# A change to a kernel

A Trainium2 kernel in raw Bass. Each change is traced through the code before it is run; then its result is given, and at the end why.

## The inputs

From the reference program:

~~~python
D_MODEL = 1024
BATCH = 1
SEQ = 1024
DEPTH = 2
N_A = max(1, DEPTH // 2)
N_B = DEPTH - N_A
D_RNN = 1280
RNN_BLOCKS = 10
RNN_BW = D_RNN // RNN_BLOCKS
CONV_WIDTH = 4
LRU_C = 8.0
N_HEADS = 8
QK_NOPE = 128
QK_ROPE = 64
V_DIM = 128
KV_RANK = 256
Q_RANK = 384
ROPE_THETA = 10000.0
Q_BLOCK = 128
ATTN_SCALE = (QK_NOPE + QK_ROPE) ** -0.5
EPS = 1e-6
DA_HEADS = 8
DA_HEAD_DIM = 64
DA_WIDTH = DA_HEADS * 2 * DA_HEAD_DIM
SSD_WIDTH = D_MODEL
SSD_HEAD_DIM = 64
SSD_HEADS = SSD_WIDTH // SSD_HEAD_DIM
SSD_GROUPS = 2
SSD_STATE = 128
SSD_CONV = 4
SSD_CHUNK = 128
SSD_CONV_DIM = SSD_WIDTH + 2 * SSD_GROUPS * SSD_STATE
SW_HEADS = 16
SW_KV_HEADS = 2
SW_GQ = SW_HEADS // SW_KV_HEADS
SW_HEAD_DIM = 64
SW_WIDTH = SW_HEADS * SW_HEAD_DIM
SW_KV_WIDTH = SW_KV_HEADS * SW_HEAD_DIM
WINDOW = 128
EPS_2 = 1e-5
N_EVEN = (DEPTH + 1) // 2
N_ODD = DEPTH // 2
EVEN_IN = 4 * DA_WIDTH + SSD_WIDTH + SSD_CONV_DIM + SSD_HEADS
ODD_IN = 2 * SW_WIDTH + 2 * SW_KV_WIDTH
def setup_inputs(seed=0):
    out = dict(first_inputs(seed))
    for name, value in second_inputs(seed + 1).items():
        if name != "x":
            out[name + "_2"] = value
    return out
def setup_inputs(seed=0):
    import zlib
    import numpy as np
    out = dict(_drawn_inputs(seed))
    spreads = {}
    factors = {'norm_a': 4.263,
     'b_rg': 8.0,
     'b_ig': 8.0,
     'norm_kv': 8.0,
     'kv_norm': 8.0,
     'norm_b': 8.0,
     'q_norm': 8.0,
     'norm_a_2': 2.871,
     'conv_b_a_2': 3.682,
     'ssd_norm_a_2': 4.879,
     'lambda_q1_a_2': 4.699,
     'lambda_k1_a_2': 8.0,
     'subln_a_2': 8.0,
     'norm_c_2': 8.0,
     'b_in_c_2': 5.678,
     'final_norm_2': 22.661,
     'd_skip_a_2': 7.371,
     'sinks_c_2': 36.39}
    for name, (base, spread) in spreads.items():
        noise = np.random.default_rng([zlib.crc32(name.encode()), seed]).standard_normal(out[name].shape)
        drawn = base * np.exp(spread * noise) if base else spread * noise
        out[name] = __import__('jax').numpy.asarray(drawn.astype(out[name].dtype))
    for name, factor in factors.items():
        out[name] = (out[name] * factor).astype(out[name].dtype)
    return out
~~~

## The kernel

This version passes the check below. Parts that the changes do not touch are left out, as marked.

~~~python
from contextlib import ExitStack
import numpy as np
import concourse.bass as bass
from concourse import mybir
from concourse.alu_op_type import AluOpType as ALU
F32 = mybir.dt.float32
F32R = mybir.dt.float32r
ACT = mybir.ActivationFunctionType
AX = mybir.AxisListType
P = 128
S = 1024
HALF = 512
D = 1024
DT = D // P
QT = S // P
QG = 2 * P
RNN_TILES = 10
# ... lines 18 to 20 left out
DA_SCALE = 64.0 ** -0.5
# ... lines 22 to 25 left out
EPS1, EPS2 = 1e-6, 1e-5
BIG = 1e30
# ... lines 28 to 34 left out
VEC, _at = {}, 0
for _n, _w in VEC_LAYOUT:
    VEC[_n] = _at
    _at += _w
VECS = _at
# ... lines 40 to 45 left out
ROWS = _at
class Core:
# ... lines 48 to 51 left out
    def sem(self, name):
        return self.ctx.enter_context(self.nc.semaphore(name))
    def sems(self, prefix, names):
        s = {n: self.nc.alloc_semaphore(name=f"{prefix}_{n}") for n in names.split()}
        self.stage_sems += s.values()
        return s
# ... lines 58 to 61 left out
class Link:
    def __init__(self, eng, sem, per=0, b=0):
        self.eng, self.sem, self.base, self.n = eng, sem, per * b, 0
    def __call__(self, ins):
        self.n += 1
        ins.then_inc(self.sem, 1)
        self.eng.wait_ge(self.sem, self.base + self.n)
def bank(ap, n):
    return ap[:, n * HALF:(n + 1) * HALF]
def as_f32(ap):
    return ap.bitcast(F32)
class Tile:
    def __init__(self, j0, h, per, i):
        self.slot = (j0 + h) % 2
        self.before = (j0 + h) // 2 + (per // 2) * i
        self.first = isinstance(self.before, int) and self.before == 0
# ... lines 78 to 83 left out
def split_hi(act, k, t, width=DT * P):
    act.wait_ge(k.w_loaded[t.slot], t.before * 16 + 16)
    if not t.first:
        act.wait_ge(k.tile_done[t.slot], t.before)
    act.activation(k.w_hi_sb[:, t.slot, 0:width], k.w_raw[:, t.slot, 0:width],
                   ACT.Copy).then_inc(k.w_hi[t.slot], 1)
def split_lo(dve, k, t, width=DT * P):
    dve.wait_ge(k.w_hi[t.slot], t.before + 1)
    dve.tensor_tensor(k.w_lo_sb[:, t.slot, 0:width], k.w_raw[:, t.slot, 0:width],
                      as_f32(k.w_hi_sb[:, t.slot, 0:width]), ALU.subtract).then_inc(k.w_lo[t.slot], 1)
# ... lines 94 to 97 left out
def wait_tile(pe, k, t):
    pe.wait_ge(k.w_lo[t.slot], t.before + 1)
    if not t.first:
        pe.wait_ge(k.acc_free[t.slot], t.before)
def multiply_part(pe, k, t, acc, kt, kts, wk0=0, x0=0):
# ... lines 103 to 107 left out
def multiply(pe, k, t, acc, kts, wk0=0, x0=0, operand=None):
    for kt in range(kts):
        if operand is not None:
            pe.wait_ge(operand[0], operand[1] + kt + 1)
        mm = multiply_part(pe, k, t, acc, kt, kts, wk0, x0)
    return mm
STATS = "ss v sd chain diag rb"
def stats_pe_sum(pe, k, s, b, ss, inv, squares_sum=None):
    sq = k.stat_sq if squares_sum is None else squares_sum
    if "sq" in s:
        pe.wait_ge(s["sq"], b + 1)
    for t in range(QT):
        mm = pe.matmul(ss[:, t:t + 1], sq[:, t * P:(t + 1) * P], k.inv_col[:, inv:inv + 1],
                       start=True, stop=True)
    mm.then_inc(s["ss"], 1)
def stats_pe_spread(pe, k, s, b, rb):
    pe.wait_ge(s["diag"], b * QT + QT)
    for n in range(2):
        mm = pe.matmul(bank(rb, n), k.ones[:, :], bank(k.stat_diag, n), start=True, stop=True)
    mm.then_inc(s["rb"], 1)
def stats_act(act, k, s, b):
    act.wait_ge(s["v"], b + 1)
    act.activation(k.stat[:, 1, :], k.stat[:, 0, :], ACT.Sqrt).then_inc(s["sd"], 1)
def stats_dve(dve, k, s, b, ss, eps):
    v, sd, r, u = (k.stat[:, n, :] for n in range(4))
    dve.wait_ge(s["ss"], b + 1)
    dve.tensor_scalar(v, ss[:, 0:QT], eps, None, ALU.add).then_inc(s["v"], 1)
    link = Link(dve, s["chain"], 5, b)
# ... lines 136 to 139 left out
    link(dve.tensor_scalar(u, u, -0.5, 1.5, ALU.mult, ALU.add))
    link(dve.tensor_tensor(r, r, u, ALU.mult))
# ... lines 142 to 178 stand in the diff
                link(dve.tensor_reduce(k.small[:, n:n + 1], stage[:, 0:64], AX.X, ALU.add))
# ... lines 180 to 219 stand in the diff
    s = k.sems(prefix, STATS + " scaled hi lo sum")
# ... lines 221 to 227 stand in the diff
                              ALU.subtract).then_inc(s["lo"], 1)
        @block.tensor
        def _(pe):
            if stats:
                stats_pe_sum(pe, k, s, 0, ss, inv)
                stats_pe_spread(pe, k, s, 0, rb)
            if product is not None:
                t = Tile(k.tile, 0, 2, 0)
                wait_tile(pe, k, t)
                multiply(pe, k, t, product, tiles, operand=(s["lo"], 0)).then_inc(k.tile_done[t.slot], 1)
        @block.gpsimd
        def _(pool):
            for d in range(tiles if squared else 0):
                pool.wait_ge(s["hi"], d + 1)
                pool.wait_ge(s["sum"], d + 1)
                pool.tensor_tensor(k.stat_sq[:, :], k.stat_sq[:, :], tmp[:, d % 2, :], ALU.add).then_inc(s["sum"], 1)
        @block.scalar
        def _(act):
            if stats:
                stats_act(act, k, s, 0)
            for d in range(tiles if squared else 0):
                act.wait_ge(s["scaled"], d + 1)
                if d >= 2:
                    act.wait_ge(s["sum"], d)
                act.activation(tmp[:, d % 2, :], src[:, d, :], ACT.Square).then_inc(s["hi"], 1)
            for d in range(tiles if not in_place else 0):
                act.wait_ge(s["scaled"], d + 1)
                act.activation(k.xh[:, x0 + d, :], tmp[:, d % 2, :], ACT.Copy).then_inc(s["hi"], 1)
        @block.vector
        def _(dve):
# ... lines 258 to 262 left out
            for d in range(tiles):
# ... lines 264 to 266 left out
                dve.scalar_tensor_tensor(out=out, in0=src[:, d, :],
                                         scalar=k.vec[:, VEC[gain] + d:VEC[gain] + d + 1], in1=rb,
                                         op0=ALU.mult, op1=ALU.mult).then_inc(s["scaled"], 1)
                if not in_place and d >= 1:
                    low(dve, d - 1)
            if not in_place:
                low(dve, tiles - 1)
def project_scratch(k, prefix, y0, kts, with_squares):
    nc = k.nc
    j0, iters = k.tile, DT // 2
    k.tile += DT
    s = k.sems(prefix, "in0 in1 in2 in3 hi lo one sum")
# ... lines 279 to 285 stand in the diff
                sp.dma_start(raw[:, d, :], k.y_dram[y0 + d]).then_inc(s[f"in{d}"], 16)
            for d in range(4, kts):
                sp.wait_ge(s["lo"], d - 3)
                sp.dma_start(raw[:, d % 4, :], k.y_dram[y0 + d]).then_inc(s[f"in{d % 4}"], 16)
            with sp.Fori(0, iters) as i:
                for h in range(2):
                    load_ahead(sp, k, j0, h, 2, i)
        def out_tile(pe, i, h, operand=None):
            t = Tile(j0, h, 2, i)
            wait_tile(pe, k, t)
            multiply(pe, k, t, k.acc[:, t.slot, :], kts, operand=operand).then_inc(k.tile_done[t.slot], 1)
        @block.tensor
        def _(pe):
            out_tile(pe, 0, 0, (s["lo"], 0))
            out_tile(pe, 0, 1)
            with pe.Fori(1, iters) as i:
                for h in range(2):
                    out_tile(pe, i, h)
# ... lines 304 to 318 left out
        def _(dve):
# ... lines 320 to 323 left out
            with dve.Fori(0, iters) as i:
                for h in range(2):
# ... lines 326 to 329 left out
                    dve.tensor_tensor(r, k.acc[:, t.slot, :], r, ALU.add).then_inc(k.acc_free[t.slot], 1)
        @block.gpsimd
        def _(pool):
            if with_squares:
                pool.memset(k.stat_sq[:, :], 0.0).then_inc(s["sum"], 1)
                with pool.Fori(0, iters) as i:
                    for h in range(2):
                        pool.wait_ge(s["one"], 2 * i + h + 1)
                        pool.wait_ge(s["sum"], 2 * i + h + 1)
                        pool.tensor_tensor(k.stat_sq[:, :], k.stat_sq[:, :], sq[:, h, :],
                                           ALU.add).then_inc(s["sum"], 1)
def project_long(k, prefix, y0, kts):
    nc = k.nc
    j0, iters, extra, per = k.tile, DT // 2, kts - DT, 4
    k.tile += 2 * DT
    s = k.sems(prefix, "in0 in1 in2 in3 hi lo sum")
    with ExitStack() as c:
# ... lines 347 to 353 stand in the diff
        def tiles(i, o):
            return Tile(j0, 2 * o, per, i), Tile(j0, 2 * o + 1, per, i)
        def resid_tile(i, o):
            return k.resid[:, bass.ds(2 * i + o, 1), :].rearrange("p a s -> p (a s)")
        @block.sync
        def _(sp):
            for d in range(kts):
                if d >= 4:
                    sp.wait_ge(s["lo"], d - 3)
                sp.dma_start(raw[:, d % 4, :], k.y_dram[y0 + d]).then_inc(s[f"in{d % 4}"], 16)
            with sp.Fori(0, iters) as i:
                for h in range(per):
                    load_ahead(sp, k, j0, h, per, i)
        @block.tensor
        def _(pe):
            def output(i, o, begun):
                one, two = tiles(i, o)
# ... lines 371 to 394 left out
        def _(act):
# ... lines 396 to 398 left out
            with act.Fori(0, iters) as i:
                for o in range(2):
                    one, two = tiles(i, o)
# ... lines 402 to 407 left out
        def _(dve):
            for d in range(kts):
                dve.wait_ge(s["hi"], d + 1)
                dve.tensor_tensor(low[d], raw[:, d % 4, :], as_f32(high[d]), ALU.subtract).then_inc(s["lo"], 1)
            with dve.Fori(0, iters) as i:
                for o in range(2):
                    one, two = tiles(i, o)
# ... lines 415 to 420 left out
        def _(pool):
            pool.memset(k.stat_sq[:, :], 0.0).then_inc(s["sum"], 1)
            with pool.Fori(0, iters) as i:
                for o in range(2):
                    one, two = tiles(i, o)
                    pool.wait_ge(k.acc_free[one.slot], one.before + 1)
                    pool.wait_ge(s["sum"], 2 * i + o + 1)
                    pool.tensor_tensor(k.stat_sq[:, :], k.stat_sq[:, :], sq[:, o, :], ALU.add).then_inc(s["sum"], 1)
SERIES = [1 / 15, 1 / 13, 1 / 11, 1 / 9, 1 / 7, 1 / 5, 1 / 3]
def softplus_front(link, dve, x, neg, mag):
    link(dve.tensor_scalar(neg, x, -1.0, None, ALU.mult))
    return dve.tensor_tensor(mag, x, neg, ALU.max)
def softplus_back(link, dve, x, e, u, w, p, out):
    link(dve.tensor_scalar(u, e, 2.0, None, ALU.add))
    link(dve.reciprocal(w, u))
    link(dve.tensor_tensor(u, e, w, ALU.mult))
    link(dve.tensor_tensor(w, u, u, ALU.mult))
    link(dve.tensor_scalar(p, w, 1 / 17, None, ALU.mult))
    for c in SERIES:
        link(dve.scalar_tensor_tensor(out=p, in0=p, scalar=c, in1=w, op0=ALU.add, op1=ALU.mult))
# ... lines 441 to 481 stand in the diff
        def _(sp):
            with sp.Fori(0, iters) as i:
                for q in range(2):
                    for h in range(3):
                        load_ahead(sp, k, j0, 3 * q + h, per, i)
                    b = 2 * i + q
                    sp.wait_ge(s["y"], b + 1)
                    sp.dma_start(k.y_dram[bass.ds(b, 1)].rearrange("a p c -> (a p) c"), y[:, :]
                                 ).then_inc(s["stored"], 16)
            sp.wait_ge(s["stored"], 16 * RNN_TILES)
        @block.tensor
        def _(pe):
            def two(i, begun=0):
                for q in range(2):
# ... lines 496 to 502 left out
                    pe.wait_ge(s["xcl"], b + 1)
                    pe.wait_ge(s["thi"], b)
                    for g, out in ((0, k.acc[:, t_.slot, :]), (1, k.aux[:, 0, :])):
                        w = slice(g * P, g * P + P)
                        for n in range(2):
                            mm = three_passes(pe, bank(out, n), k.w_hi_sb[:, t_.slot, w],
                                              k.w_lo_sb[:, t_.slot, w], bank(xch, n), bank(xcl, n),
                                              True, True)
                    mm.then_inc(k.tile_done[t_.slot], 1)
            two(0, 1)
            with pe.Fori(1, iters) as i:
# ... lines 514 to 519 stand in the diff
                    tx, tgate, tr, tnext = (Tile(j0, 3 * q + h, per, i) for h in range(4))
                    split_hi(act, k, tgate)
                    act.wait_ge(k.tile_done[tx.slot], tx.before + 1)
                    act.wait_ge(s["bi"], b)
                    act.activation(u[:, 3:S + 3], k.acc[:, tx.slot, :], ACT.Copy)
                    act.activation(xc[:, :], k.acc[:, tx.slot, :], ACT.Identity, scale=col("conv_w", 30 + b),
                                   bias=col("conv_b", b)).then_inc(k.acc_free[tx.slot], 1)
                    act.wait_ge(s["taps"], 3 * b + 3)
                    act.activation(xch[:, :], xc[:, :], ACT.Copy).then_inc(s["xch"], 1)
                    split_hi(act, k, tr, 2 * P)
                    act.wait_ge(k.tile_done[tgate.slot], tgate.before + 1)
                    act.activation(tg[:, :], k.acc[:, tgate.slot, :], ACT.Tanh, scale=0.5).then_inc(s["tg"], 1)
# ... lines 532 to 535 left out
                    act.activation(thi[:, :], k.aux[:, 0, :], ACT.Tanh, scale=0.5,
                                   bias=col("b_ig", b)).then_inc(s["thi"], 1)
                    act.wait_ge(k.acc_free[tr.slot], tr.before + 1)
                    act.wait_ge(s["scan"], b)
                    act.activation(a[:, :], thr[:, :], ACT.Exp, scale=k.decay[:, 0, bass.ds(b, 1)],
                                   bias=k.decay[:, 0, bass.ds(b, 1)]).then_inc(s["a"], 1)
                    act.activation(t[:, :], thr[:, :], ACT.Tanh, scale=k.decay[:, 1, bass.ds(b, 1)],
                                   bias=k.decay[:, 1, bass.ds(b, 1)]).then_inc(s["t"], 1)
                    act.wait_ge(s["a"], b + 1)
                    act.activation(a2[:, :], a[:, :], ACT.Square).then_inc(s["a2"], 1)
                    act.wait_ge(s["v"], b + 1)
                    act.activation(a2[:, :], t[:, :], ACT.Sqrt).then_inc(s["root"], 1)
        @block.vector
# ... lines 549 to 554 stand in the diff
                    tx, tgate, tr, tnext = (Tile(j0, 3 * q + h, per, i) for h in range(4))
                    split_lo(dve, k, tgate)
                    dve.wait_ge(k.acc_free[tx.slot], tx.before + 1)
                    link = Link(dve, s["taps"], 3, b)
# ... lines 559 to 562 left out
                    dve.wait_ge(s["xch"], b + 1)
                    dve.tensor_tensor(xcl[:, :], xc[:, :], as_f32(xch[:, :]), ALU.subtract).then_inc(s["xcl"], 1)
# ... lines 565 to 581 left out
                    dve.tensor_tensor_scan(y[:, :], a[:, :], bi[:, :], 0.0, ALU.mult, ALU.add).then_inc(s["scan"], 1)
# ... lines 583 to 594 left out
def latent_attention(k, tables):
    nc = k.nc
    with ExitStack() as outer:
# ... lines 598 to 601 left out
        with ExitStack() as mid:
            ckv = mid.enter_context(nc.sbuf_tensor("mla_ckv", [P, KV_KT, S], F32))
            cq = mid.enter_context(nc.sbuf_tensor("mla_cq", [P, Q_KT, S], F32))
            normalise(k, "norm_kv", k.resid, DT, 0, "norm_kv", EPS1, 0,
                      product=k.acc[:, k.tile % 2, :])
            mla_keys(k, ckv, ka, kb, rope, t12, tables)
            normalise(k, "norm_b", k.resid, DT, 0, "norm_b", EPS1, 0,
                      product=k.acc[:, k.tile % 2, :], stats=False)
# ... lines 610 to 619 left out
def mla_keys(k, ckv, ka, kb, rope, t12, tables):
    nc = k.nc
# ... lines 622 to 628 stand in the diff
            for h in range(3):
                load_ahead(sp, k, j0, h, 2, 0)
        @block.tensor
        def _(pe):
            for h in range(1, 3):
                t = Tile(j0, h, 2, 0)
                wait_tile(pe, k, t)
                multiply(pe, k, t, k.acc[:, t.slot, :], DT).then_inc(k.tile_done[t.slot], 1)
# ... lines 637 to 649 left out
        def _(dve):
# ... lines 651 to 657 left out
            dve.tensor_tensor(t12[:, 0, :], t12[:, 0, :], t12[:, 1, :], ALU.add).then_inc(s["rot"], 1)
            dve.wait_ge(s["kah"], 1)
            for half in range(2):
                dve.tensor_tensor(kb[64 * half:64 * half + 64, :], t12[:, 0, :], as_f32(ka[0:64, :]), ALU.subtract
                                  ).then_inc(s["kbl"], 1)
def mla_queries(k, cq):
# ... lines 664 to 670 stand in the diff
                load_ahead(sp, k, j0, h, 2, 0)
        @block.tensor
        def _(pe):
            for h in range(1, Q_KT):
                t = Tile(j0, h, 2, 0)
                wait_tile(pe, k, t)
                multiply(pe, k, t, k.acc[:, t.slot, :], DT).then_inc(k.tile_done[t.slot], 1)
        @block.scalar
        def _(act):
            for h in range(Q_KT):
                t = Tile(j0, h, 2, 0)
                split_hi(act, k, Tile(j0, h + 1, 2, 0))
                act.wait_ge(k.tile_done[t.slot], t.before + 1)
                act.activation(cq[:, h, :], k.acc[:, t.slot, :], ACT.Copy).then_inc(k.acc_free[t.slot], 1)
        @block.vector
        def _(dve):
            for h in range(Q_KT):
                split_lo(dve, k, Tile(j0, h + 1, 2, 0))
def mla_gates(k, ckv, cq):
# ... lines 690 to 692 left out
    s = k.sems("mlag", "tanh stored0 stored1 one sum " + STATS)
    with ExitStack() as c:
        tg = c.enter_context(nc.sbuf_tensor("mlag_tg", [P, S], F32))
# ... lines 696 to 702 stand in the diff
            return 2 * i + h if isinstance(i, int) else None
        def rounds(eng, tile):
# ... lines 705 to 711 left out
        def _(sp):
            def tile(i, h):
                load_ahead(sp, k, j0, h, 2, i)
                t = Tile(j0, h, 2, i)
                sp.wait_ge(k.acc_free[t.slot], t.before + 1)
                sp.dma_start(k.g_dram[bass.ds(2 * i + h, 1)].rearrange("a p c -> (a p) c"), g[:, h, :]
                             ).then_inc(s[f"stored{h}"], 16)
            rounds(sp, tile)
            for h in range(2):
                sp.wait_ge(s[f"stored{h}"], 16 * iters)
# ... lines 722 to 738 left out
        def _(pool):
            for n in range(len(squared)):
                total = k.stat_sq if n < KV_KT else sum_q
                started = 1 if n < KV_KT else 2
                if n in (0, KV_KT):
                    pool.memset(total[:, :], 0.0).then_inc(s["sum"], 1)
                pool.wait_ge(s["one"], n + 1)
                pool.wait_ge(s["sum"], n + started)
                pool.tensor_tensor(total[:, :], total[:, :], sq[:, n % 2, :], ALU.add).then_inc(s["sum"], 1)
# ... lines 748 to 782 left out
def mla_heads(k, ka, kb, rope, t12):
# ... lines 784 to 787 left out
    s = k.sems("mlah", "ra rot qah qal qh kh vtr vh vl gate stored s_full top shifted exp rec p pt pth ptl pv y")
    with ExitStack() as c:
        def sb(name, shape, dt=F32):
            return c.enter_context(nc.sbuf_tensor("mlah_" + name, shape, dt))
        q2, k2 = sb("q2", [P, 2, S], F32R), sb("k2", [P, 2, S], F32R)
        qh, ql = (k.xh[:, 5, :], q2[:, 0, :]), (k.xl[:, 5, :], q2[:, 1, :])
        kh, kl = (k.xh[:, 6, :], k2[:, 0, :]), (k.xl[:, 6, :], k2[:, 1, :])
        vh, vl = k.xh[:, 7, :], k.xl[:, 7, :]
        qa = sb("qrope", [P, 2, S], F32R)
# ... lines 797 to 803 stand in the diff
        def tile(name, i, par, ahead=0):
            return Tile(j0, 4 * (par + ahead) + "vkqr".index(name), per, i)
# ... lines 806 to 825 left out
        def pe_units(pe, name, t, before, first, count):
            kts, x0 = shapes[name]
# ... lines 828 to 1000 left out
        def dve_evacuate(dve, name, t, b, par):
# ... lines 1002 to 1011 left out
            elif name in ("k", "q"):
                hi, lo = (kh[par], kl[par]) if name == "k" else (qh[par], ql[par])
# ... lines 1014 to 1065 left out
def differential_attention(k, tables):
# ... lines 1067 to 1070 left out
    s = k.sems("da", "table kal qah qbh qal qbr kah kac kbl vtr vh vl tanh o y_out stored sq s_full top "
                     "shifted exp rec p pt pth ptl pv y " + STATS)
    with ExitStack() as c:
        def sb(name, shape, dt=F32):
            return c.enter_context(nc.sbuf_tensor("da_" + name, shape, dt))
        qa, qb, ka, kb = (sb(n, [P, 2, S], F32R) for n in ("qa", "qb", "ka", "kb"))
        v2 = sb("v", [P, 2, S], F32R)
        vh, vl = v2[:, 0, :], v2[:, 1, :]
# ... lines 1079 to 1085 stand in the diff
        def v_tile(b):
            return Tile(j0, 0, per, b)
# ... lines 1088 to 1214 left out
        def _(pool):
            def head(b, last):
                pool.wait_ge(s["qah"], 2 * b + 2)
                to, q = (x.rearrange("p m (t l) -> p (m t) l", l=P) for x in (qb[0:64, :, :], as_f32(qa[0:64, :, :])))
                pool.tensor_tensor(to, q, k.ones[0:64, :].unsqueeze(1).to_broadcast([64, 2 * QT, P]),
                                   ALU.mult).then_inc(s["qbh"], 1)
            heads(pool, head)
# ... lines 1222 to 1247 left out
        def _(act):
# ... lines 1249 to 1257 left out
            def head(b, last):
                for t in range(QT):
                    for m in range(2):
                        act.wait_ge(s["shifted"], 2 * (QT * b + t) + m + 1)
                        act.wait_ge(s["p"], QT * b + t)
                        act.activation(probs[m][:, 0:att_keys(t)], k.aux[:, m, 0:att_keys(t)], ACT.Exp,
                                       scale=DA_SCALE, bias=k.att[:, 1, t % 2, m:m + 1],
# ... lines 1265 to 1322 left out
        def _(dve):
# ... lines 1324 to 1326 left out
            first = k.vec[64:128, VEC["slope8"]:VEC["slope8"] + 1]
# ... lines 1328 to 1400 left out
def conv_tiles(k):
    nc = k.nc
    j0, iters = k.tile, CONV_TILES // 2
    k.tile += CONV_TILES
    s = k.sems("conv", "edge taps tanh y stored")
# ... lines 1406 to 1412 stand in the diff
                for h in range(2):
                    load_ahead(sp, k, j0, h, 2, i)
                    sp.wait_ge(s["y"], 2 * i + h + 1)
                    sp.dma_start(k.g_dram[bass.ds(2 * i + h, 1)].rearrange("a p c -> (a p) c"), y[:, :]
                                 ).then_inc(s["stored"], 16)
            sp.wait_ge(s["stored"], 16 * CONV_TILES)
        @block.tensor
        def _(pe):
            with pe.Fori(0, iters) as i:
                for h in range(2):
                    t = Tile(j0, h, 2, i)
                    wait_tile(pe, k, t)
                    multiply(pe, k, t, k.acc[:, t.slot, :], DT).then_inc(k.tile_done[t.slot], 1)
        @block.scalar
        def _(act):
            with act.Fori(0, iters) as i:
                for h in range(2):
# ... lines 1430 to 1434 left out
                    act.activation(xc[:, :], k.acc[:, t.slot, :], ACT.Identity,
                                   scale=k.vec[:, bass.ds(VEC["conv_w2"] + 36 + b, 1)],
# ... lines 1437 to 1440 left out
        def _(dve):
            dve.memset(u[:, 0:3], 0.0).then_inc(s["edge"], 1)
            dve.wait_ge(s["edge"], 1)
            with dve.Fori(0, iters) as i:
                for h in range(2):
# ... lines 1446 to 1454 left out
                    dve.wait_ge(s["stored"], 16 * b)
                    dve.scalar_tensor_tensor(out=y[:, :], in0=tg[:, :], scalar=1.0, in1=xc[:, :],
                                             op0=ALU.add, op1=ALU.mult).then_inc(s["y"], 1)
def step_sizes_and_z(k, tab):
# ... lines 1459 to 1462 left out
    s = k.sems("dt", "zero turned link mag e ea neg da cs diff exps csc cst stored stored0 stored1")
    with ExitStack() as c:
# ... lines 1465 to 1471 stand in the diff
        def by_chunk(ap):
            return ap.rearrange("p (c h) -> p c h", h=SSD_HEADS)
# ... lines 1474 to 1574 left out
def ssd_chunks(k, tab):
    nc = k.nc
    s = k.sems("ssd", "in_x in_z in_c zero cur bch bcl tx tz tb cb xs tanh zs btokh btokl cbm xdt xdd xdth xddh "
                      "xdtl xddl e1 e2 e g gh gl yo st yd h1 h hh hl xd y1 y2 y3 yy sq v sd rms yn yt y stored")
    H8 = SSD_HEADS // 2
    with ExitStack() as c:
        def sb(name, shape):
            return c.enter_context(nc.sbuf_tensor("ssd_" + name, shape, F32))
        xbc, zc, e = sb("xbc", [P, CONV_TILES, P]), sb("zc", [P, Z_TILES, P]), sb("e", [P, SSD_HEADS, P])
        xs, xdt, xdd, tz, zs, h, yy, yt = (sb(n, [P, S]) for n in "xs xdt xdd tz zs h yy yt".split())
# ... lines 1585 to 1591 stand in the diff
        btokh, btokl = (x[:, 5, HALF:HALF + QG] for x in (k.xh, k.xl))
        px, pz, pb, po = k.acc[:, 0, :], k.acc[:, 1, :], k.aux[:, 0, :], k.aux[:, 1, :]
        def heads(ap):
            return ap.rearrange("p (h d) -> p h d", d=HD)
        def head_col(n):
            return cur[:, n, :].unsqueeze(2).to_broadcast([P, SSD_HEADS, HD])
# ... lines 1598 to 1825 left out
def window_attention(k, const):
# ... lines 1827 to 1832 left out
    with ExitStack() as c:
        def sb(name, shape, dt=F32R):
            return c.enter_context(nc.sbuf_tensor("sw_" + name, shape, dt))
# ... lines 1836 to 1840 left out
        probs = sb("probs", [P, 2, 2, QG], F32)
        dist_r = sb("dist", [P, 2 * QG])
# ... lines 1843 to 1849 stand in the diff
            return Tile(j0, 2 + 2 * par, per, i)
        def g_tile(i, par):
            return Tile(j0, 3 + 2 * par, per, i)
        def rows(e):
            return slice(64 * e, 64 * e + 64)
# ... lines 1855 to 1893 left out
        def _(pe):
# ... lines 1895 to 1909 left out
            def pair(i, par, last):
                p = 2 * i + par
                nxt = (q_tile(i, par + 1), g_tile(i, par + 1))
                for n in range(QT):
# ... lines 1914 to 1932 left out
                    first = max(n - 1, 0)
# ... lines 1934 to 1960 left out
        def act_slopes(act, p, par):
            for e in range(2):
                act.activation(diag[:, par, e, 0, :], k.ident[:, :], ACT.Copy,
                               scale=k.row[:, bass.ds(ROW["slopes8"] + 2 * p + e, 1)]).then_inc(s["dgh"], 1)
# ... lines 1965 to 2039 left out
            dve.tensor_tensor(t[:, 6, :], t[:, 5, :], t[:, 4, :], ALU.add).then_inc(s["sum"], 1)
# ... lines 2041 to 2101 left out
def build(nc, stream, x_t, const, tables, vec, rows, out, y_dram, g_dram, z_dram, cs_dram, stop=99):
    with ExitStack() as ctx:
        k = Core(nc, ctx)
        k.stream, k.y_dram, k.g_dram, k.z_dram, k.cs_dram = stream, y_dram, g_dram, z_dram, cs_dram
        def sb(name, shape, dt=F32):
            return ctx.enter_context(nc.sbuf_tensor(name, shape, dt))
        k.resid = sb("resid", [P, DT, S])
        k.xh = sb("operand_hi", [P, DT, S], F32R)
        k.xl = sb("operand_lo", [P, DT, S], F32R)
        k.w_raw = sb("w_raw", [P, 2, DT * P])
        k.w_hi_sb = sb("w_hi", [P, 2, DT * P], F32R)
        k.w_lo_sb = sb("w_lo", [P, 2, DT * P], F32R)
        k.vec = sb("vec", [P, VECS])
        k.row = sb("row", [P, ROWS])
        k.ident = sb("ident", [P, P])
        k.ident_r = sb("ident_r", [P, P], F32R)
        k.ones = sb("ones", [P, P])
        k.triu = sb("triu", [P, P])
        k.mask_r = sb("mask_r", [P, 2 * QG], F32R)
        k.inv_col = sb("inv_col", [P, 8])
        k.small = sb("small", [P, 8])
        k.small16 = sb("small16", [P, SSD_HEADS])
        k.neg_lam = sb("neg_lam", [P, 1])
        k.decay = sb("decay", [P, 2, RNN_TILES])
        k.att = sb("att", [P, 4, 2, 2])
        k.stat = sb("stat", [P, 4, QT])
        k.stat_sq = sb("stat_sq", [P, S])
        k.stat_diag = sb("stat_diag", [P, S])
        k.acc = ctx.enter_context(nc.psum_tensor("acc", [P, 2, S], F32))
        k.aux = ctx.enter_context(nc.psum_tensor("aux", [P, 2, S], F32))
        for name in ("w_loaded", "w_hi", "w_lo", "tile_done", "acc_free"):
            two = [k.sem(f"{name}{n}") for n in range(2)]
            if name == "w_loaded":
                k.w_loaded = two
# ... lines 2136 to 2138 left out
                k.w_lo = two
            elif name == "tile_done":
# ... lines 2141 to 2152 stand in the diff
        if stop > 1:
            latent_attention(k, tables)
        k.end_layer()
        if stop > 2:
            normalise(k, "final1", k.resid, DT, 0, "final1", EPS1, 0, in_place=True, squared=True)
            normalise(k, "norm_a2", k.resid, DT, 0, "norm_a2", EPS2, 0, product=k.acc[:, 0, :])
# ... lines 2159 to 2165 left out
        if stop > 3:
            normalise(k, "norm_c2", k.resid, DT, 0, "norm_c2", EPS2, 0, product=k.acc[:, k.tile % 2, :])
            window_attention(k, const)
# ... lines 2169 to 2175 stand in the diff
                    sp.dma_start(out[d], k.resid[:, d, :]).then_inc(s, 16)
                sp.wait_ge(s, 16 * DT)
# ... lines 2178 to 2182 left out
def pack(x, norm_a, w_in_a, conv_w, conv_b, w_rg, b_rg, w_ig, b_ig, lru_lambda, w_out_a, norm_kv,
# ... lines 2184 to 2188 left out
    rows = []
# ... lines 2190 to 2194 left out
    one, two = ft(w_out_a[0][:1024]), ft(w_out_a[0][1024:])
# ... lines 2196 to 2220 left out
    stream = np.concatenate(rows)
# ... lines 2222 to 2233 left out
    vec = np.zeros((P, VECS), np.float32)
# ... lines 2235 to 2239 left out
    row = np.zeros((1, ROWS), np.float32)
# ... lines 2241 to 2245 left out
    x_t = np.ascontiguousarray(x[0].T).reshape(DT, P, S)
    return stream, x_t, vec, row
def constants():
    p, j = np.arange(P)[:, None], np.arange(QG)[None]
    ident = np.eye(P)
    mask = np.concatenate([np.where(j > p, -BIG, 0), np.where(j > p + P, -BIG, 0)], 1)
    dist = np.concatenate([np.where((d >= 0) & (d < P), d, BIG) for d in (p - j, P + p - j)], 1)
    const = np.concatenate([ident, mask, np.triu(np.ones((P, P))), dist], 1).astype(np.float32)
# ... lines 2254 to 2262 left out
def kernel(**inputs):
    import concourse.bacc as bacc
    from concourse.bass_utils import run_bass_kernel_spmd
    stream, x_t, vec, rows = pack(**{n: np.asarray(a) for n, a in inputs.items()})
    const, tables = constants()
# ... lines 2268 to 2278 left out
~~~

## The check

Each version is built for the chip and then run in the instruction-level simulator with its race detector on. The run must end, and the outputs must be finite and agree with the reference within bounds. A version can fail by a data race, a semaphore race, a deadlock, NaN or inf, wrong values, a read of memory that it has not written, or a refusal by the build. The simulator fills memory that was never written with NaN and refuses most reads of bytes that still belong to an earlier tile. The race detector takes semaphore waits and drains, with what follows from them, as order. Queue order serves between TensorE's matmuls and transposes, except in the row-tile case below; on another engine it does not order a compute instruction's write after an earlier compute instruction's read, whatever the distance. It also counts as data races, when nothing orders them, two engines on one PSUM bank and 32-partition quadrant, reads included; two matmuls from different row tiles of one tiling mode into one bank and quadrant; and two Pool instructions in which different Q7 cores both read or both write the same 16 partitions, the cores being counted from each operand's start partition. A wait on an engine's compute instruction covers its earlier compute instructions. Most reads of SBUF or PSUM bytes last written under another tensor's name are refused, padding included.

## Change 1, to the kernel above

~~~diff
--- before.py
+++ after.py
@@ -142,37 +142,95 @@
     for t in range(QT):
         dve.tensor_scalar(k.stat_diag[:, t * P:(t + 1) * P], k.ident[:, :], r[:, t:t + 1], None,
                           ALU.mult).then_inc(s["diag"], 1)
-def setup(k, x_t, const, vec, rows):
+def begin(k, x_t, const, vec, rows):
     nc = k.nc
-    s = k.sems("setup", "const x tables d_link lam g_copy")
+    s = k.sems("begin", "vecs row ident mask triu x0 x1 x2 x3 x4 x5 x6 x7 fill d_link lam sqr sum scaled hi lo " + STATS)
+    ss, rb = k.aux[:, 1, :], k.aux[:, 0, :]
+    first = Tile(0, 0, 2, 0)
     with ExitStack() as c:
-        stage = c.enter_context(nc.sbuf_tensor("setup_stage", [P, 1024], F32))
-        block = c.enter_context(nc.Block())
+        stage = c.enter_context(nc.sbuf_tensor("begin_stage", [P, 1024], F32))
+        sq = c.enter_context(nc.sbuf_tensor("begin_sq", [P, 2, S], F32))
+        tmp = c.enter_context(nc.sbuf_tensor("begin_tmp", [P, 2, S], F32))
+        block = c.enter_context(nc.Block(no_gpsimd_drain=True))
+        def gain(d):
+            return k.vec[:, VEC["norm_a"] + d:VEC["norm_a"] + d + 1]
         @block.sync
         def _(sp):
-            sp.dma_start(k.vec[:, :], vec).then_inc(s["const"], 16)
-            sp.dma_start(k.row[:, :], rows.to_broadcast([P, ROWS])).then_inc(s["const"], 16)
-            sp.dma_start(k.ident[:, :], const[:, 0:128]).then_inc(s["const"], 16)
-            sp.dma_start(stage[:, 0:512], const[:, 128:640]).then_inc(s["const"], 16)
-            sp.dma_start(k.triu[:, :], const[:, 640:768]).then_inc(s["const"], 16)
             for d in range(DT):
-                sp.dma_start(k.resid[:, d, :], x_t[d]).then_inc(s["x"], 16)
-            for h in range(2):
-                sp.wait_ge(s["tables"], 1)
-                sp.dma_start(k.w_raw[:, h, :], k.stream[h]).then_inc(k.w_loaded[h], 16)
+                sp.dma_start(k.resid[:, d, :], x_t[d]).then_inc(s[f"x{d}"], 16)
+                if d == 1:
+                    sp.dma_start(k.w_raw[:, 0, :], k.stream[0]).then_inc(k.w_loaded[0], 16)
+                if d == 3:
+                    sp.dma_start(k.vec[:, :], vec).then_inc(s["vecs"], 16)
+                    sp.dma_start(k.ident[:, :], const[:, 0:128]).then_inc(s["ident"], 16)
+            sp.dma_start(k.w_raw[:, 1, :], k.stream[1]).then_inc(k.w_loaded[1], 16)
+            sp.dma_start(k.row[:, :], rows.to_broadcast([P, ROWS])).then_inc(s["row"], 16)
+            sp.dma_start(stage[:, 0:512], const[:, 128:640]).then_inc(s["mask"], 16)
+            sp.dma_start(k.triu[:, :], const[:, 640:768]).then_inc(s["triu"], 16)
+            sp.wait_ge(s["triu"], 16)
+        @block.tensor
+        def _(pe):
+            pe.wait_ge(s["fill"], 6)
+            pe.wait_ge(s["sum"], DT - 1)
+            stats_pe_sum(pe, k, s, 0, ss, 0)
+            stats_pe_spread(pe, k, s, 0, rb)
+            wait_tile(pe, k, first)
+            multiply(pe, k, first, k.acc[:, 0, :], DT, operand=(s["lo"], 0)).then_inc(k.tile_done[first.slot], 1)
+        @block.scalar
+        def _(act):
+            for d in range(DT):
+                act.wait_ge(s[f"x{d}"], 16)
+                if d == 0:
+                    act.activation(k.stat_sq[:, :], k.resid[:, 0, :], ACT.Square).then_inc(s["sqr"], 1)
+                    continue
+                if d >= 3:
+                    act.wait_ge(s["sum"], d - 2)
+                act.activation(sq[:, d % 2, :], k.resid[:, d, :], ACT.Square).then_inc(s["sqr"], 1)
+                if d == 4:
+                    split_hi(act, k, first)
+            stats_act(act, k, s, 0)
+            for d in range(DT):
+                act.wait_ge(s["scaled"], d + 1)
+                act.activation(k.xh[:, d, :], tmp[:, d % 2, :], ACT.Copy).then_inc(s["hi"], 1)
+            act.wait_ge(s["d_link"], 8)
+            act.activation(k.small[:, 3:5], k.small[:, 0:2], ACT.Exp).then_inc(s["lam"], 1)
         @block.vector
         def _(dve):
-            dve.memset(k.w_raw[:, :, :], 0.0).then_inc(s["tables"], 1)
-            dve.memset(k.ones[:, :], 1.0).then_inc(s["g_copy"], 1)
+            dve.memset(k.ones[:, :], 1.0).then_inc(s["fill"], 1)
             for n, width in enumerate((1024, 384, 256, 128, 512)):
-                dve.memset(k.inv_col[:, n:n + 1], 1.0 / width).then_inc(s["g_copy"], 1)
-            dve.wait_ge(s["const"], 80)
-            dve.tensor_copy(k.ident_r[:, :], k.ident[:, :]).then_inc(s["g_copy"], 1)
-            dve.tensor_copy(k.mask_r[:, :], stage[:, 0:512]).then_inc(s["g_copy"], 1)
+                dve.memset(k.inv_col[:, n:n + 1], 1.0 / width).then_inc(s["fill"], 1)
+            for d in range(1, DT):
+                dve.wait_ge(s["sqr"], d + 1)
+                if d > 1:
+                    dve.wait_ge(s["sum"], d - 1)
+                dve.tensor_tensor(k.stat_sq[:, :], k.stat_sq[:, :], sq[:, d % 2, :], ALU.add).then_inc(s["sum"], 1)
+                if d == 5:
+                    split_lo(dve, k, first)
+            dve.wait_ge(s["ident"], 16)
+            stats_dve(dve, k, s, 0, ss, EPS1)
+            dve.wait_ge(s["vecs"], 16)
+            dve.wait_ge(s["rb"], 1)
+            for d in range(DT):
+                if d >= 2:
+                    dve.wait_ge(s["lo"], d - 1)
+                dve.scalar_tensor_tensor(out=tmp[:, d % 2, :], in0=k.resid[:, d, :], scalar=gain(d), in1=rb,
+                                         op0=ALU.mult, op1=ALU.mult).then_inc(s["scaled"], 1)
+                if d >= 1:
+                    dve.wait_ge(s["hi"], d)
+                    dve.tensor_tensor(k.xl[:, d - 1, :], tmp[:, (d - 1) % 2, :], as_f32(k.xh[:, d - 1, :]),
+                                      ALU.subtract).then_inc(s["lo"], 1)
+            dve.wait_ge(s["hi"], DT)
+            dve.tensor_tensor(k.xl[:, DT - 1, :], tmp[:, (DT - 1) % 2, :], as_f32(k.xh[:, DT - 1, :]),
+                              ALU.subtract).then_inc(s["lo"], 1)
+            dve.tensor_copy(k.ident_r[:, :], k.ident[:, :])
+            dve.wait_ge(s["mask"], 16)
+            dve.tensor_copy(k.mask_r[:, :], stage[:, 0:512]).then_inc(s["fill"], 1)
             link = Link(dve, s["d_link"])
             for name, width in (("b_rg", 10), ("b_ig", 10), ("conv_w2", 48), ("conv_b2", 12)):
-                c = slice(VEC[name], VEC[name] + width)
-                link(dve.tensor_scalar(k.vec[:, c], k.vec[:, c], 0.5, None, ALU.mult))
+                at = slice(VEC[name], VEC[name] + width)
+                link(dve.tensor_scalar(k.vec[:, at], k.vec[:, at], 0.5, None, ALU.mult))
+            dve.wait_ge(s["row"], 16)
+            dve.wait_ge(s["fill"], 7)
             for n in range(2):
                 a, b = ROW["lq1"] + 128 * n, ROW["lk1"] + 128 * n
                 link(dve.tensor_tensor(stage[:, 0:64], k.row[:, a:a + 64], k.row[:, b:b + 64], ALU.mult))
@@ -180,40 +238,6 @@
             dve.wait_ge(s["lam"], 1)
             link(dve.tensor_tensor(k.small[:, 2:3], k.small[:, 3:4], k.small[:, 4:5], ALU.subtract))
             link(dve.tensor_scalar(k.neg_lam[:, :], k.small[:, 2:3], LAMBDA_INIT, -1.0, ALU.add, ALU.mult))
-        @block.scalar
-        def _(act):
-            act.wait_ge(s["d_link"], 8)
-            act.activation(k.small[:, 3:5], k.small[:, 0:2], ACT.Exp).then_inc(s["lam"], 1)
-            act.wait_ge(s["x"], 128)
-            split_hi(act, k, Tile(0, 0, 2, 0))
-        @block.gpsimd
-        def _(pool):
-            pool.wait_ge(s["x"], 128)
-        @block.tensor
-        def _(pe):
-            pe.wait_ge(s["g_copy"], 8)
-def squares(k, prefix, src_tile, tiles):
-    nc = k.nc
-    s = k.sems(prefix, "one sum")
-    with ExitStack() as c:
-        sq = c.enter_context(nc.sbuf_tensor(prefix + "_sq", [P, 2, S], F32))
-        block = c.enter_context(nc.Block())
-        @block.scalar
-        def _(act):
-            for d in range(tiles):
-                if d >= 2:
-                    act.wait_ge(s["sum"], d - 1)
-                act.activation(sq[:, d % 2, :], src_tile(d), ACT.Square).then_inc(s["one"], 1)
-        @block.vector
-        def _(dve):
-            for d in range(tiles):
-                dve.wait_ge(s["one"], d + 1)
-                if d == 0:
-                    dve.tensor_copy(k.stat_sq[:, :], sq[:, 0, :]).then_inc(s["sum"], 1)
-                else:
-                    dve.wait_ge(s["sum"], d)
-                    dve.tensor_tensor(k.stat_sq[:, :], k.stat_sq[:, :], sq[:, d % 2, :],
-                                      ALU.add).then_inc(s["sum"], 1)
 def normalise(k, prefix, src, tiles, x0, gain, eps, inv, in_place=False, product=None, stats=True, squared=False,
               factors=0):
     nc = k.nc
@@ -221,7 +245,7 @@
     ss, rb = k.aux[:, 1, :], k.aux[:, factors, :]
     with ExitStack() as c:
         tmp = c.enter_context(nc.sbuf_tensor(prefix + "_tmp", [P, 2, S], F32))
-        block = c.enter_context(nc.Block())
+        block = c.enter_context(nc.Block(no_gpsimd_drain=True))
         def low(dve, d):
             dve.wait_ge(s["hi"], d + 1)
             dve.tensor_tensor(k.xl[:, x0 + d, :], tmp[:, d % 2, :], as_f32(k.xh[:, x0 + d, :]),
@@ -279,7 +303,7 @@
     with ExitStack() as c:
         raw = c.enter_context(nc.sbuf_tensor(prefix + "_raw", [P, 4, S], F32))
         sq = c.enter_context(nc.sbuf_tensor(prefix + "_sq", [P, 2, S], F32))
-        block = c.enter_context(nc.Block())
+        block = c.enter_context(nc.Block(no_gpsimd_drain=True))
         @block.sync
         def _(sp):
             for d in range(min(kts, 4)):
@@ -347,7 +371,7 @@
         raw = c.enter_context(nc.sbuf_tensor(prefix + "_raw", [P, 4, S], F32))
         sq = c.enter_context(nc.sbuf_tensor(prefix + "_sq", [P, 2, S], F32))
         x2h, x2l = (c.enter_context(nc.sbuf_tensor(prefix + n, [P, extra, S], F32R)) for n in ("_hi", "_lo"))
-        block = c.enter_context(nc.Block())
+        block = c.enter_context(nc.Block(no_gpsimd_drain=True))
         high = [k.xh[:, d, :] for d in range(DT)] + [x2h[:, d, :] for d in range(extra)]
         low = [k.xl[:, d, :] for d in range(DT)] + [x2l[:, d, :] for d in range(extra)]
         widths = (DT * P, extra * P)
@@ -441,41 +465,20 @@
     link(dve.scalar_tensor_tensor(out=p, in0=p, scalar=1.0, in1=u, op0=ALU.add, op1=ALU.mult))
     link(dve.tensor_scalar(p, p, 2.0, None, ALU.mult))
     link(dve.scalar_tensor_tensor(out=out, in0=x, scalar=0.0, in1=p, op0=ALU.max, op1=ALU.add))
-def rnn_decay(k):
-    nc = k.nc
-    s = k.sems("decay", "link mag e")
-    n = RNN_TILES
-    with ExitStack() as c:
-        w = c.enter_context(nc.sbuf_tensor("decay_work", [P, 7, n], F32))
-        block = c.enter_context(nc.Block())
-        @block.vector
-        def _(dve):
-            link = Link(dve, s["link"])
-            y = w[:, 0, :]
-            link(dve.tensor_scalar(y, k.vec[:, VEC["lam"]:VEC["lam"] + n], -1.0, None, ALU.mult))
-            softplus_front(link, dve, y, w[:, 1, :], w[:, 2, :]).then_inc(s["mag"], 1)
-            dve.wait_ge(s["e"], 1)
-            softplus_back(link, dve, y, w[:, 3, :], w[:, 4, :], w[:, 5, :], w[:, 6, :], w[:, 1, :])
-            link(dve.tensor_scalar(k.decay[:, 0, :], w[:, 1, :], -4.0, None, ALU.mult))
-            link(dve.tensor_scalar(k.decay[:, 1, :], w[:, 1, :], 4.0, None, ALU.mult))
-            split_lo(dve, k, Tile(0, 0, 2, 0))
-        @block.scalar
-        def _(act):
-            act.wait_ge(s["mag"], 1)
-            act.activation(w[:, 3, :], w[:, 2, :], ACT.Exp, scale=-1.0).then_inc(s["e"], 1)
 def rglru(k):
     nc = k.nc
     per, iters = 6, RNN_TILES // 2
     j0 = k.tile
     k.tile += per * iters
-    s = k.sems("rnn", "edge taps xch xcl tg thi a t a2 v root bi bt scan y stored")
+    s = k.sems("rnn", "edge taps xch xcl tg thi a t a2 v root bi bt scan y stored dlink mag e")
     with ExitStack() as c:
         def sb(name, cols=S, dt=F32):
             return c.enter_context(nc.sbuf_tensor("rnn_" + name, [P, cols], dt))
         u = sb("u", S + 4)
         xc, tg, sg, thr, thi, a, t, a2, bi, y = (sb(n) for n in "xc tg sg thr thi a t a2 bi y".split())
         xch, xcl = sb("xch", S, F32R), sb("xcl", S, F32R)
-        block = c.enter_context(nc.Block())
+        dw = c.enter_context(nc.sbuf_tensor("decay_work", [P, 7, RNN_TILES], F32))
+        block = c.enter_context(nc.Block(no_gpsimd_drain=True))
         def col(name, b):
             return k.vec[:, bass.ds(VEC[name] + b, 1)]
         @block.sync
@@ -514,6 +517,9 @@
                 two(i)
         @block.scalar
         def _(act):
+            act.wait_ge(s["mag"], 1)
+            act.activation(dw[:, 3, :], dw[:, 2, :], ACT.Exp, scale=-1.0).then_inc(s["e"], 1)
+            act.wait_ge(s["dlink"], 19)
             with act.Fori(0, iters) as i:
                 for q in range(2):
                     b = 2 * i + q
@@ -549,6 +555,14 @@
         def _(dve):
             dve.memset(u[:, 0:3], 0.0).then_inc(s["edge"], 1)
             dve.wait_ge(s["edge"], 1)
+            link = Link(dve, s["dlink"])
+            minus = dw[:, 0, :]
+            link(dve.tensor_scalar(minus, k.vec[:, VEC["lam"]:VEC["lam"] + RNN_TILES], -1.0, None, ALU.mult))
+            softplus_front(link, dve, minus, dw[:, 1, :], dw[:, 2, :]).then_inc(s["mag"], 1)
+            dve.wait_ge(s["e"], 1)
+            softplus_back(link, dve, minus, dw[:, 3, :], dw[:, 4, :], dw[:, 5, :], dw[:, 6, :], dw[:, 1, :])
+            link(dve.tensor_scalar(k.decay[:, 0, :], dw[:, 1, :], -4.0, None, ALU.mult))
+            link(dve.tensor_scalar(k.decay[:, 1, :], dw[:, 1, :], 4.0, None, ALU.mult))
             with dve.Fori(0, iters) as i:
                 for q in range(2):
                     b = 2 * i + q
@@ -622,7 +636,7 @@
     j0 = k.tile
     k.tile += 3
     s = k.sems("mlak", "table ra rot kah kac kbl")
-    with nc.Block() as block:
+    with nc.Block(no_gpsimd_drain=True) as block:
         @block.sync
         def _(sp):
             sp.dma_start(rope[:, :], tables[0]).then_inc(s["table"], 16)
@@ -664,7 +678,7 @@
     nc = k.nc
     j0 = k.tile
     k.tile += Q_KT
-    with nc.Block() as block:
+    with nc.Block(no_gpsimd_drain=True) as block:
         @block.sync
         def _(sp):
             for h in range(Q_KT):
@@ -696,7 +710,7 @@
         g = c.enter_context(nc.sbuf_tensor("mlag_g", [P, 2, S], F32))
         sq = c.enter_context(nc.sbuf_tensor("mlag_sq", [P, 2, S], F32))
         sum_q = c.enter_context(nc.sbuf_tensor("mlag_sum_q", [P, S], F32))
-        block = c.enter_context(nc.Block())
+        block = c.enter_context(nc.Block(no_gpsimd_drain=True))
         squared = [ckv[:, d, :] for d in range(KV_KT)] + [cq[:, d, :] for d in range(Q_KT)]
         peeled = 2
         def number(i, h):
@@ -797,7 +811,7 @@
         vt, g, y = (sb(n, [P, S]) for n in ("vt", "g", "y"))
         pth, ptl = (sb(n, [P, QT, QG], F32R) for n in ("pth", "ptl"))
         probs = (k.stat_sq, k.stat_diag)
-        block = c.enter_context(nc.Block())
+        block = c.enter_context(nc.Block(no_gpsimd_drain=True))
         proj = k.acc[:, 0, :]
         turned, out_v = k.acc[:, 1, 0:HALF], k.acc[:, 1, HALF:HALF + QG]
         shapes = {"v": (KV_KT, Q_KT), "k": (KV_KT, Q_KT), "q": (Q_KT, 0), "r": (Q_KT, 0)}
@@ -1079,7 +1093,7 @@
         vt, both, o, g = (sb(n, [P, S]) for n in ("vt", "both", "o", "g"))
         pth, ptl = (sb(n, [P, QT, QG], F32R) for n in ("pth", "ptl"))
         probs = (k.stat_sq, k.stat_diag)
-        block = c.enter_context(nc.Block())
+        block = c.enter_context(nc.Block(no_gpsimd_drain=True))
         proj = k.acc[:, 0, :]
         turned, out_v = k.acc[:, 1, 0:HALF], k.acc[:, 1, HALF:HALF + QG]
         ss, rb = k.aux[:, 1, :], k.aux[:, 0, :]
@@ -1406,7 +1420,7 @@
     with ExitStack() as c:
         u = c.enter_context(nc.sbuf_tensor("conv_u", [P, S + 4], F32))
         xc, tg, y = (c.enter_context(nc.sbuf_tensor("conv_" + n, [P, S], F32)) for n in "xc tg y".split())
-        block = c.enter_context(nc.Block())
+        block = c.enter_context(nc.Block(no_gpsimd_drain=True))
         @block.sync
         def _(sp):
             with sp.Fori(0, iters) as i:
@@ -1465,7 +1479,7 @@
         z = c.enter_context(nc.sbuf_tensor("z_out", [P, 2, S], F32))
         raw = c.enter_context(nc.sbuf_tensor("dt_raw", [P, S], F32))
         wk = c.enter_context(nc.sbuf_tensor("dt_work", [P, 10, w], F32))
-        block = c.enter_context(nc.Block())
+        block = c.enter_context(nc.Block(no_gpsimd_drain=True))
         x, neg, mag, e, u, v, p, da, cs, cst = (wk[:, n, :] for n in range(10))
         a = k.small16[:, :]
         t_dt = Tile(j0, 0, 2, 0)
@@ -1585,7 +1599,7 @@
         cur = sb("cur", [P, 5, SSD_HEADS])
         cbm = sb("cbm", [P, 2, P])
         st = sb("st", [P, 5, 2])
-        block = c.enter_context(nc.Block())
+        block = c.enter_context(nc.Block(no_gpsimd_drain=True))
         gh, gl = (x[:, 0:2, :].rearrange("p a (h l) -> p (a h) l", l=P) for x in (k.xh, k.xl))
         xdth, xdtl, xddh, xddl, hh, hl = (x[:, n, :] for n in (2, 3, 4) for x in (k.xh, k.xl))
         bch, bcl = (x[:, 5, 0:HALF].rearrange("p (t l) -> p t l", l=P) for x in (k.xh, k.xl))
@@ -1843,7 +1857,7 @@
         g = sb("g", [P, S], F32)
         st = sb("st", [P, 2, 8, 2], F32)
         y, tg, vt = k.stat_sq, k.stat_diag, g
-        block = c.enter_context(nc.Block())
+        block = c.enter_context(nc.Block(no_gpsimd_drain=True))
         scores = [k.aux[:, 0, n * HALF:(n + 1) * HALF] for n in range(2)]
         turned, out_v = k.aux[:, 1, 0:HALF], k.aux[:, 1, HALF:HALF + QG]
         def q_tile(i, par):
@@ -2141,12 +2155,7 @@
                 k.tile_done = two
             else:
                 k.acc_free = two
-        def resid(d):
-            return k.resid[:, d, :]
-        setup(k, x_t, const, vec, rows)
-        rnn_decay(k)
-        squares(k, "sq_a", resid, DT)
-        normalise(k, "norm_a", k.resid, DT, 0, "norm_a", EPS1, 0, product=k.acc[:, k.tile % 2, :])
+        begin(k, x_t, const, vec, rows)
         rglru(k)
         project_long(k, "out_a", 0, RNN_TILES)
         k.end_layer()
@@ -2169,7 +2178,7 @@
             project_scratch(k, "out_sw", 0, DT, True)
             normalise(k, "final2", k.resid, DT, 0, "final2", EPS2, 0, in_place=True)
         s = k.sem("stored_out")
-        with nc.Block() as block:
+        with nc.Block(no_gpsimd_drain=True) as block:
             @block.sync
             def _(sp):
                 for d in range(DT):
~~~

### Trace

1. Hunks in order.
 - `setup` becomes `begin`. It has new semaphores and buffers `begin_stage` (4 KiB), `begin_sq` (8 KiB) and `begin_tmp` (8 KiB). It does the loads, the squares, the statistics, the norm_a scaling and the first product into `k.acc[:, 0, :]`. `squares` and the `w_raw` memset go.
 - `normalise`, both projections, mla, da, conv, dt, ssd, sw and the output block take `no_gpsimd_drain=True`.
 - `rnn_decay` folds into `rglru`, with `dw` and semaphores `dlink mag e`.
 - `build` calls `begin` alone.

2. Loads. Does any reader run before its DMA? Each x tile has its own semaphore, and ACT waits `s[f"x{d}"], 16`. DVE reads `k.resid` in the scaling pass with no x wait of its own. At d=7 it has waited `sqr` 8, which ACT reaches only after all eight x waits, so that order follows. `vecs`, `ident`, `mask` and `row` are each waited by DVE before use, with full counts of 16. SP waits `triu`. `w_loaded[0]` is waited in `split_hi`, and `w_loaded[1]` belongs to the next stage. No two in-flight DMAs share a semaphore, which is what the Trainium skill's DMA page asks for.

3. Squares ring. ACT d=0 writes `stat_sq`. d=1 writes sq slot 1, d=2 slot 0, and d=3 slot 1 after `sum` 1. The add at d makes `sum` equal d, so `sum` 1 means that slot 1's d=1 reader is done. d=4 waits 2 (reader of d=2) and d=7 waits 5 (reader of d=5). DVE d=1 waits `sqr` 2, covering `stat_sq` and slot 1. d=2 waits `sum` 1 and d=7 waits `sum` 6, so each read-modify-write follows the previous one. The ring closes.

4. Splits inside that loop. Can they deadlock? ACT runs `split_hi(first)` after square 4, needing only `w_loaded[0]`; `Tile(0, 0, 2, 0)` has slot 0 and before 0, so `first` is true and there is no `tile_done` wait. DVE runs `split_lo` at d=5 after `sqr` 6, which ACT issues after the split. ACT d=5 waits `sum` 3, already due. There is no cycle. `w_lo[0]` becomes 1, as `wait_tile` wants.

5. Statistics. PE waits `fill` 6, and ones plus five `inv_col` columns give exactly 6. It also waits `sum` 7, the last add. Does `"sq" in s` add a wait that nobody meets? The names hold `sqr`, not `sq`, so the branch is skipped, and `sum` does that job. `ss` is in aux row 1 and `rb` in row 0, two different bank pairs. DVE reads `ss` after `s["ss"]` and `rb` after `s["rb"]`, while the following matmuls go to `acc`. The remaining PSUM accesses meet on no bank. Part of `stats_dve` is left out, but it is unchanged and starts its chain at base 0.

6. Scaling ring. d=0 writes tmp 0. d=1 writes tmp 1, waits `hi` 1, and low(0) makes `lo` 1. d=2 waits `lo` 1 and overwrites tmp 0; low(0) has read it, and ACT's copy is covered by `hi` 1. d=7 waits `lo` 6, so low(5) has left slot 1. The tail waits `hi` 8 and makes `lo` 8. PE's product waits `lo` kt+1, and DVE's earlier `hi` wait orders `xh[kt]`. In1 is the only PSUM input, which the PSUM page allows on VectorE.

7. The tail of `begin`. `stage[:, 0:512]` is read into `mask_r`, whose increment makes `fill` 7. The stage write at 0:64 waits `fill` 7, so that write-after-read is ordered. `ident_r` has no increment, but the wait on `fill` 7 covers it. `d_link` gets four vec scalings plus two ops for each of two n, which is 8, and ACT's `d_link` 8 is met. `lam` then frees the last two links. The scaled vec ranges do not include `norm_a`.

8. Removed memset of `w_raw`: could a partial tile leave NaN? Both slots are written whole here from `k.stream[h]`. Nothing printed reads beyond that.

9. `rglru`. Count `dlink`: minus 1, front 1, and back 5 + 7 (SERIES) + 3 = 15, then two decay writes. The total is 1 + 1 + 15 + 2 = 19, and ACT waits 19 before reading `k.decay`. `mag` is incremented by the unlinked op; ACT waits it, and DVE's `e` wait orders the rest. ACT does nothing before that pair, so no cycle forms. `dw` adds 280 bytes. `k.vec` at `lam` was loaded in `begin` and waited there. The tile numbering agrees: `normalise` showed no advance of `k.tile`, and `rglru` starts at 0 with tile 0 already multiplied, as `two(0, 1)` expects.

10. The drain flag. What then orders Pool's last write at a block's end? In `normalise(..., squared=True)` the last `pool.tensor_tensor(k.stat_sq...)` raises `sum`, and no printed line waits for that final value. The next stage, `norm_a2`, has PE read `k.stat_sq` with no `sq` semaphore. `project_scratch("out_sw", ..., True)` before `final2` is the same shape, and so perhaps is `project_long`, with `end_layer` unseen after it. The order rests wholly on the block boundary. The flag drops Pool's drain; nothing printed says that it drops the engines' meeting at the block's end. If Pool still signals there from a compute instruction and others wait, the check's rule for compute instructions, that a wait on an engine's compute instruction covers its earlier compute instructions, gives the order. The Trainium skill's PSUM page warns that an increment on a sequencer nop is no completion signal, so a bare signal would leave a race. The Block's exit is not printed. This one stays open.

11. Do other Pool results leave a block? `qbh` in da is an increment on the producing op, for consumers within the block. `mla_gates` sums into `stat_sq` and `sum_q` with its STATS in the same block, readers left out. These add nothing beyond step 10. Semaphores: `begin` takes 27 and `rnn` 19.

12. Weighing. All counts and rings in the new code agree, and the moved decay work is fully linked. A candidate fault is the Pool write of `stat_sq` crossing a block end without a drain, which would be a data race with PE. It depends on the exit barrier, and the printed lines do not show that barrier being removed. The overwrite of `stage[:, 0:64]` inside the stage code is covered by `dve.wait_ge(s["fill"], 7)`. The forecast is a pass, with a data race as the main alternative.

Verdict before the run: it passes the check (chance of passing: 71 in 100).

### Result

The version failed with a data race.

~~~text
RaceCondition: Single-core race (core 0)
READ(stat_sq) without proper synchronization with prior op WRITE(stat_sq) which is Pool instruction #41, but this READ is only synchronized with Pool instructions through #40.
Prior Instruction I-6082 :  PL TensorTensor wait:S[final1_sum]>=8 out=[dt.float32@stat_sq_set:[[1024, 128], [1, 1024]]] in=[dt.float32@stat_sq_set:[[1024, 128], [1, 1024]], dt.float32@final1_tmp_set+1024:[[2048, 128], [1, 1024]]] op=AluOpType.add  update:S[final1_sum]++1
Current Instruction I-6163 :  PE Matmult out=[dt.float32@aux_set+1024:[[2048, 128], [1, 1]]] in=[dt.float32@inv_col_set:[[8, 128], [1, 1]], dt.float32@stat_sq_set:[[1024, 128], [1, 128]]] start_tensor_calc=True stop_tensor_calc=True tile_size=(128, 128) tile_position=(0, 0) 
~~~

## Trying a fix

Step 10 found this. I-6082, Pool #41, is its last `stat_sq` add, with `final1_sum` at 8 before it; I-6163 is PE's read in `norm_a2`. Each Pool tail needs a wait on its own final `sum`, in `project_scratch` and `project_long` too.

~~~diff
--- before.py
+++ after.py
@@ -266,4 +266,6 @@
                 pool.wait_ge(s["sum"], d + 1)
                 pool.tensor_tensor(k.stat_sq[:, :], k.stat_sq[:, :], tmp[:, d % 2, :], ALU.add).then_inc(s["sum"], 1)
+            if squared:
+                pool.wait_ge(s["sum"], tiles + 1)
         @block.scalar
         def _(act):
@@ -363,4 +365,5 @@
                         pool.tensor_tensor(k.stat_sq[:, :], k.stat_sq[:, :], sq[:, h, :],
                                            ALU.add).then_inc(s["sum"], 1)
+                pool.wait_ge(s["sum"], DT + 1)
 def project_long(k, prefix, y0, kts):
     nc = k.nc
@@ -451,4 +454,5 @@
                     pool.wait_ge(s["sum"], 2 * i + o + 1)
                     pool.tensor_tensor(k.stat_sq[:, :], k.stat_sq[:, :], sq[:, o, :], ALU.add).then_inc(s["sum"], 1)
+            pool.wait_ge(s["sum"], DT + 1)
 SERIES = [1 / 15, 1 / 13, 1 / 11, 1 / 9, 1 / 7, 1 / 5, 1 / 3]
 def softplus_front(link, dve, x, neg, mag):
~~~

Order through #40 matches Pool's own wait for `sum` 8, so the block end likely still carries what Pool has waited for. A wait for 9 then covers #41. All three counts are one start plus eight adds, so none should deadlock. `mla_gates` and da likely have consumers inside their blocks. The main risk is a Pool access in left-out lines of another undrained block. Chance of passing: 85 in 100.

The patched version passed the check.

The pass confirms the `final1` cure: Pool's wait for its last increment puts the add before the boundary, and every `no_gpsimd_drain=True` stays. No hunk ran alone, and the patched version was not run on a chip. The failing run got past `project_long` without its wait and stopped before `out_sw`, so neither run shows that the waits in `project_long` and `project_scratch` were needed. "Each Pool tail needs a wait" is too wide: the tails of `mla_gates` and da got none and passed. The start counted for `final1` and the consumers in those two blocks rest on left-out lines.

## Why change 1 failed

The rule that decides is the check's: it takes waits and drains, with what follows from them, as order. By the flag's name, the plain `nc.Block()` before the change drained Pool at the block's end; the block's exit itself is not printed. The Trainium skill's PSUM page gives the mechanism: a sequencer signal follows dispatch, while a drain waits for an idle engine.

A chip would likely be harmed (not run): by the GPSIMD page, completion gates only what waits on the semaphore.

The trace in hindsight. Step 10 reached the exact pair, then left it open: "nothing printed says that it drops the engines' meeting at the block's end". Its favourable branch supposed that Pool signals there from a compute instruction. The same step cited the warning that a bare signal is no completion, and the flag's own name says that what goes is Pool's drain. The rule "a wait on an engine's compute instruction covers its earlier compute instructions" speaks, in the check's words, of a compute instruction, and nothing printed waited on Pool's last add or on a later Pool compute instruction.

Step 12 then weighed this as the minor alternative on the ground that no printed line removes the barrier, which does not answer the missing drain.

Step 10 rightly hedged on `project_long`, naming the `end_layer` that follows it; the body of `end_layer` is left out, but the run stopped only at `final1`, so something likely ordered that earlier case. Step 10's second place, `out_sw` before `final2`, gets a wait in the patched version, as does `project_long`. The counts in steps 3 to 9 hold.

To carry over. When a block's end loses its Pool drain, find each block's last Pool write that a later stage reads, and check that an explicit drain of Pool before a boundary, or a wait, covers that write; the wait may be for its own increment, here `tiles + 1`, or for a later Pool compute instruction's, made either before the boundary or by the reader itself.
